# A change to a kernel

A Trainium2 kernel in Tile. Each change is traced through the code before it is run; then its result is given, and at the end why.

## The inputs

From the reference program:

~~~python
D_MODEL = 1024
BATCH = 1
SEQ = 512
DEPTH = 2
DEC_BATCH = 8
DEC_SEQ = 4
PAST_LEN = 1024
PAGE_SIZE = 128
HEAD_DIM = 64
SSM_HEAD_DIM = 64
SSM_HEADS = D_MODEL // SSM_HEAD_DIM
SSM_WIDTH = SSM_HEADS * SSM_HEAD_DIM
SSM_STATE = 128
SSM_GROUPS = 2
SSM_CHUNK = 128
CONV_K = 4
CONV_DIM = SSM_WIDTH + 2 * SSM_GROUPS * SSM_STATE
SWA_HEADS = D_MODEL // HEAD_DIM
SWA_KV_HEADS = 4
WINDOW = 128
FOX_HEADS = D_MODEL // HEAD_DIM
FOX_KV_HEADS = 4
FOX_Q_BLOCK = 128
FOX_FORGET_BIAS = 3.0
MEM_LEN = 256
XA_HEADS = 4
XA_HEAD_DIM = 128
XA_WIDTH = XA_HEADS * XA_HEAD_DIM
FFN_HIDDEN = ((8 * D_MODEL + 3 * 256 - 1) // (3 * 256)) * 256
N_EVEN = (DEPTH + 1) // 2
N_ODD = DEPTH // 2
EVEN_PROJ = SSM_WIDTH + CONV_DIM + SSM_HEADS + (SWA_HEADS + 2 * SWA_KV_HEADS) * HEAD_DIM
ODD_PROJ = (FOX_HEADS + 2 * FOX_KV_HEADS) * HEAD_DIM + FOX_HEADS
RMS_EPS = 1e-6
NEG_INF = -1e30
kernel_name = 'hybrid_ssd_swa_fox_step'
~~~

The reference program's inputs, by name, type and shape:

~~~text
x_prompt: float32 [1, 512, 1024]
x_sample: float32 [8, 4, 1024]
state_ssm: float32 [1, 8, 16, 64, 128]
state_conv: float32 [1, 8, 3, 1536]
cache_swa_k: float32 [1, 8, 128, 4, 64]
cache_swa_v: float32 [1, 8, 128, 4, 64]
cache_fox_k: float32 [1, 80, 128, 4, 64]
cache_fox_v: float32 [1, 80, 128, 4, 64]
cache_fox_logf: float32 [1, 80, 128, 16]
cache_mem_k: float32 [2, 8, 256, 4, 128]
cache_mem_v: float32 [2, 8, 256, 4, 128]
page_table: int32 [8, 8]
mem_prompt: float32 [1, 256, 1024]
norm_mix: float32 [2, 1024]
norm_xa: float32 [2, 1024]
norm_mem: float32 [2, 1024]
norm_ffn: float32 [2, 1024]
w_in_even: float32 [1, 1024, 4112]
conv_w: float32 [1, 4, 1536]
conv_b: float32 [1, 1536]
dt_bias: float32 [1, 16]
a_log: float32 [1, 16]
d_skip: float32 [1, 16]
ssm_norm: float32 [1, 1024]
swa_sink: float32 [1, 16]
w_out_even: float32 [1, 2048, 1024]
w_in_odd: float32 [1, 1024, 1552]
fox_fb: float32 [1, 16]
w_out_odd: float32 [1, 1024, 1024]
w_xq: float32 [2, 1024, 512]
w_xk: float32 [2, 1024, 512]
w_xv: float32 [2, 1024, 512]
w_xo: float32 [2, 512, 1024]
w_ffn_in: float32 [2, 1024, 5632]
w_ffn_out: float32 [2, 2816, 1024]
norm_final: float32 [1024]
~~~

## The kernel

This version passes the check below. Parts that the changes do not touch are left out, as marked.

~~~python
import numpy as np
from contextlib import ExitStack
import concourse.bacc as bacc
import concourse.bass as bass
import concourse.tile as tile
from concourse import mybir
from concourse.bass_utils import run_bass_kernel_spmd
F32 = mybir.dt.float32
F32R = mybir.dt.float32r
BF16 = mybir.dt.bfloat16
I32 = mybir.dt.int32
U32 = mybir.dt.uint32
# ... lines 13 to 15 left out
PSUM = bass.MemoryType.PSUM
P = 128
D = 1024
KD = 8
NPR = 512
NSM = 32
NT = NPR + NSM
NP = 640
# ... lines 24 to 32 left out
C_ID, C_U, C_L, C_ONE, C_SWA, C_MS, C_MN = 0, 128, 256, 384, 512, 768, 896
C_UB, C_LB, C_S4, C_BLK, C_OH, C_PW, C_END = 1024, 1056, 1088, 1120, 1128, 1144, 1145
G_MIX, G_XA, G_MEM, G_FFN, G_FIN, G_SSM = 0, 16, 32, 48, 64, 72
# ... lines 36 to 51 left out
    same = s[:, None] // 4 == s[None] // 4
# ... lines 53 to 70 left out
class Rows:
    def __init__(self, prompt, sample):
        self.a, self.b = prompt, sample
    def __getitem__(self, i):
        r, b, f = i if len(i) == 3 else (*i, slice(0, 256))
        return self.b[r, f] if isinstance(b, int) and b == 4 else self.a[r, b, f]
class Net:
# ... lines 78 to 84 stand in the diff
        self.wp = pool("weights")
        self.tiny = pool("tiny")
        self.ps = pool("psum", space=PSUM)
    def nm(self, s):
        self.n += 1
        return f"{s}_{self.n}"
    def H(self, name, dt=F32):
        return self.sp.tile([P, 4 * NT], dt, tag="H", bufs=14, name=self.nm(name))
# ... lines 93 to 95 left out
    def psum(self, tag, shape, name="ps"):
        bufs = {"tr": 3, "sc": 2, "tp": 2, "pv": 1}[tag]
        return self.ps.tile(shape, F32, tag=tag, bufs=bufs, name=self.nm(name))
    def ty(self, n, name="ty"):
        return self.tiny.tile([P, n], F32, tag=f"ty{n}", bufs=6, name=self.nm(name))
    def mm(self, out, lhsT, rhs, start, stop):
        self.nc.tensor.matmul(out, lhsT, rhs, start=start, stop=stop)
    def tr(self, out, in_, k=P):
# ... lines 104 to 121 left out
    def linear(self, get, ns, KT, xh, xl, evac, tail=0, lead=0, order=(0, 1)):
        for _ in self.linear_steps(get, ns, KT, xh, xl, evac, tail, lead, order):
            pass
    def linear_steps(self, get, ns, KT, xh, xl, evac, tail=0, lead=0, order=(0, 1)):
        def run(n, c, w):
            o, N = CH[c]
            ps = self.psum("tr", [P, 288])
            for k in range(KT):
                self.acc3(ps[:, 0:N], w[0][:, k], w[1][:, k], xh[k][:, o:o + N], xl[k][:, o:o + N],
                          k == 0, k == KT - 1)
            evac(n, c, ps[:, 0:N])
        ns = list(ns)
        groups = [ns[:lead]] if lead else []
        groups += [[n] for n in ns[lead:len(ns) - tail]]
        groups += [ns[len(ns) - tail:]] if tail else []
        for g in groups:
            ws = [get(n) for n in g]
            for c in order:
                for n, w in zip(g, ws):
                    run(n, c, w)
                    yield
    def pieces(self, dram, KT, w=128):
        return lambda n: self.wpiece(dram[n], KT, w)
    def pieces2(self, dram, KT):
        have = {}
        def get(n):
            if n % 2 == 0:
                have[n // 2] = self.wpiece(dram[n // 2], KT, 256)
            hi, lo = have[n // 2]
            s = slice(128 * (n % 2), 128 * (n % 2) + 128)
            return hi[:, :, s], lo[:, :, s]
        return get
# ... lines 154 to 160 stand in the diff
        st["col"] = self.pers.tile([P, 5], F32, tag="col", bufs=3, name=self.nm("col"))
        st["b"] = self.pers.tile([P, NT], F32, tag="rb", bufs=2, name=self.nm("rb"))
# ... lines 163 to 169 stand in the diff
        hh, ll = h[k][:, o:o + N], l[k][:, o:o + N]
        if g is None:
            i = nc.scalar.copy(hh, src)
            if self.hold is not None:
                self.after(i, self.hold)
# ... lines 175 to 202 left out
        self.nc.scalar.activation(src, src, AF.Copy, scale=self.par[:, G_FIN + k:G_FIN + k + 1])
    def rstd(self, acc, col, b, blocks, more=None):
# ... lines 205 to 207 left out
        ps = self.psum("tp", [P, 8])
# ... lines 209 to 224 left out
    def norm_end(self, st, c):
        lo, N = CH[c]
        bl = [(i, o, w) for i, (o, w) in enumerate(TB) if lo <= o < lo + N]
        st["pb"][c], st["sums"][c], st["pows"][c] = self.rstd(st["acc"], st["col"], st["b"], bl, st.get("more"))
    def x_evac(self, st):
# ... lines 230 to 236 stand in the diff
        nc = self.nc
        p = v.shape[0]
        a, s, q = (self.tiny.tile([P, 80], F32, tag="lp", bufs=4, name=self.nm("lp"))[0:p, 0:n] for _ in range(3))
        nc.vector.tensor_scalar(a, v, -1.0, None, ALU.mult)
        nc.vector.tensor_tensor(a, a, v, ALU.min)
        nc.scalar.activation(a, a, AF.Exp)
        nc.vector.tensor_scalar(s, a, 2.0, None, ALU.add)
# ... lines 244 to 251 left out
        nc, I = self.nc, self.I
# ... lines 253 to 262 left out
        self.S4, self.blk = c[:, C_S4:C_S4 + 32], c[:, C_BLK:C_BLK + 8]
# ... lines 264 to 273 left out
    def zero(self, ap):
        return self.after(self.nc.gpsimd.memset(ap, 0.0), self.last)
# ... lines 276 to 282 left out
    def first(self):
        nc, I = self.nc, self.I
        self.x = Big(self, "x")
        st = self.norm_begin(G_MIX)
        m0 = self.mark()
# ... lines 288 to 296 left out
        for c, (o, N) in enumerate(CH):
            acc = st["acc"][:, o:o + N]
# ... lines 299 to 310 left out
    def mark(self):
        return self.tc.tile_snap_priority()
    def ahead(self, mark, more=0):
        return self.tc.high_priority(self.tc.tile_snap_priority() - mark + more)
# ... lines 315 to 318 left out
    def after(self, ins, prev):
        self.tc.add_manual_dep(ins.ins, prev.ins.name,
                               mybir.DependencyInfo(mybir.DependencyClass.NoSync, mybir.DependencyReason.SCHED_ONLY), reason="slot")
        return ins
    def scale_evac(self, dst, b, f=None):
        def g(n, c, ps):
            o, N = CH[c]
            d = dst(n)[:, o:o + N]
            if f is None:
                self.last = self.nc.vector.tensor_tensor(d, ps, b[:, o:o + N], ALU.mult)
# ... lines 329 to 338 stand in the diff
        for r in range(2):
            a, b = slice(64 * r, 64 * r + 64), slice(64 - 64 * r, 128 - 64 * r)
            src = kT[a, :, 0:512]
# ... lines 342 to 355 left out
    def swa_prompt(self, q, K2, V, m):
        nc = self.nc
        for c in range(4):
# ... lines 359 to 363 left out
            for r in range(2):
                for i in (0, 2):
                    hd = 8 * m + 4 * r + i
                    sc = self.psum("sc", [P, 2, 256])
# ... lines 368 to 376 left out
                    pr = self.sw.tile([P, 2, 256], F32, tag="P", bufs=3, name=self.nm("pr"))
# ... lines 378 to 404 left out
        for b2 in range(2):
# ... lines 406 to 427 left out
    def swa_sample(self, q, kT, V, last):
        nc, I, O = self.nc, self.I, self.O
        KT = self.H("skT")[:, 0:2112].rearrange("p (m b k) -> p m b k", m=2, b=8)
# ... lines 431 to 441 left out
        Qb = self.sw.tile([P, 8, 2, 2, 4, 4], F32, tag="P", bufs=3, name=self.nm("Qb"))
        self.sample_q(q, Qb)
        sc, sn = self.psum("sc", [P, 4, 128]), self.psum("sc", [P, 4, 32])
# ... lines 445 to 455 left out
        mx, nm, den, es, rec = (self.ty(4) for _ in range(5))
# ... lines 457 to 460 left out
        nc.scalar.activation(es, nm, AF.Exp, bias=self.par[:, V_SR:V_SR + 1])
# ... lines 462 to 465 left out
        PTn = self.sw.tile([32, 4, 128], F32, tag="P", bufs=3, name=self.nm("PTn"))
# ... lines 467 to 478 left out
    def even(self, st, nxt, fill):
        nc, tc, I, O = self.nc, self.tc, self.I, self.O
        with ExitStack() as es:
            ev = es.enter_context(tc.tile_pool(name="even", bufs=1))
            kT = ev.tile([P, 2, NT], F32, name="kT")
            V = ev.tile([P, 5, 256], F32, name="V")
            BC = self.H("BC").rearrange("p (k t) -> p k t", k=4)
            dt = ev.tile([P, 5, 16], F32, name="dt")
            dtA = ev.tile([P, 5, 16], F32, name="dtA")
# ... lines 488 to 510 left out
            q, xs, zs = Big(self, "q"), Big(self, "xs"), Big(self, "zs")
# ... lines 512 to 515 left out
            with tc.tile_pool(name="swa", bufs=1) as self.sw, tc.tile_pool(name="conv", bufs=1) as cv:
# ... lines 517 to 522 left out
                    t = cv.tile([P, 572], F32, tag="cy", bufs=2, name=self.nm("zt"))[:, 0:N]
                    nc.scalar.activation(t, z, AF.Tanh, scale=4.0)
                    self.last = nc.vector.scalar_tensor_tensor(z, t, 1.0, z, ALU.add, ALU.mult)
                m0 = self.mark()
# ... lines 527 to 537 left out
            with tc.tile_pool(name="ssm", bufs=1) as sm:
                oh, ol = Big(self, "oh", F32R), Big(self, "ol", F32R)
                for c in range(2):
                    o, N = CH[c]
                    for j in range(8):
                        last = self.split(oh, ol, q[j][:, o:o + N], j, o, N)
                self.x_load(I["x"], last)
                def att_evac(n, c, ps):
# ... lines 546 to 562 stand in the diff
                    o, N = CH[c]
                    x = self.x[n][:, o:o + N]
                    t = self.pers.tile([P, 288], F32, tag="sq", bufs=2, name=self.nm("oe"))[:, 0:N]
# ... lines 566 to 572 stand in the diff
        stt = cv.tile([P, 12, 8, 3], F32, name="cstate")
        nc.scalar.dma_start(stt, I["conv_state"])
# ... lines 575 to 591 left out
            y = cv.tile([P, 572], F32, tag="cy", bufs=2, name=self.nm("cy"))
# ... lines 593 to 604 left out
    def ssm(self, xs, BC, dt, dtA, sm):
        nc, I, O = self.nc, self.I, self.O
# ... lines 607 to 615 left out
        sel = sm.tile([P, 8, 2, 64], F32R, name="sel")
        oh = sm.tile([P, 16], F32R, name="ohs")
# ... lines 618 to 620 left out
        self.after(nc.vector.tensor_copy(sel, self.cst[:, C_OH:C_OH + 16].rearrange("p (j r) -> p j r", r=2).unsqueeze(3).to_broadcast([P, 8, 2, 64])), self.last)
        hs_ = self.H("hst")
        h, csT, ecsT = hs_[:, 0:1024], hs_[0:16, 1024:1536], hs_[0:16, 1536:2048]
        ps = self.psum("tp", [P, 512])
        for c in range(4):
            self.mm(ps[0:16, 128 * c:128 * c + 128], dA(c), U, True, True)
        nc.vector.tensor_copy(csT, ps[0:16])
# ... lines 628 to 634 stand in the diff
        self.mm(ps[:, 0], L, d4, True, True)
        self.mm(ps[:, 1], ones, d4, True, True)
        self.mm(ps[:, 2], U, d4, True, True)
# ... lines 638 to 643 stand in the diff
            xx = self.H("xdt")[:, 0:2048].rearrange("p (s h x) -> p s h x", s=2, h=16)
            xdt, xw = xx[:, 0], xx[:, 1]
            Bt = sm.tile([P, 2, 128], F32, tag="Bt", bufs=1, name=self.nm("Bt"))
            CBm = sm.tile([P, 2, 128], F32, tag="CBm", bufs=1, name=self.nm("CBm"))
# ... lines 648 to 654 left out
            for g in range(2):
# ... lines 656 to 659 left out
                hs = slice(8 * g, 8 * g + 8)
                nc.vector.tensor_tensor(xdt[:, hs], ps, dt[:, c, hs].unsqueeze(2).to_broadcast([P, 8, 64]), ALU.mult)
                nc.gpsimd.tensor_tensor(xw[:, hs], xdt[:, hs], wend[:, c, hs].unsqueeze(2).to_broadcast([P, 8, 64]), ALU.mult)
            for g in range(2):
                sct = []
                for f in range(2):
                    h0 = 8 * g + 4 * f
                    sp = self.psum("sc", [P, 512])
# ... lines 668 to 677 stand in the diff
                pi = self.psum("pv", [P, 4, 128])
                for j in range(4):
                    for r in range(2):
                        hh = 2 * j + r
                        self.mm(pi[64 * r:64 * r + 64, j], xdt[:, 8 * g + hh], sct[hh // 4][:, hh % 4], True, True)
# ... lines 683 to 686 left out
                if c:
                    pe = self.psum("sc", [P, 4, 128])
                    pb = self.psum("tp", [P, 4, 128])
                    for j in range(4):
                        jj = 4 * g + j
# ... lines 692 to 698 left out
                pu = self.psum("sc", [P, 512])
                self.mm(pu, Bt[:, g], xw[:, 8 * g:8 * g + 8].rearrange("p a b -> p (a b)"), True, True)
                hg = h[:, 512 * g:512 * g + 512]
                if c:
                    h3 = hg.rearrange("p (a b) -> p a b", b=64)
                    nc.gpsimd.tensor_tensor(h3, h3, eend[:, c, 8 * g:8 * g + 8].unsqueeze(2).to_broadcast([P, 8, 64]), ALU.mult)
# ... lines 705 to 710 stand in the diff
        o, N = CH[c]
        for j in range(8):
            y = xs[j][:, o:o + N]
            self.last = nc.vector.scalar_tensor_tensor(y, zs[j][:, o:o + N], 4.0, y, ALU.mult, ALU.mult)
            self.norm_tile(yn, y, j, c)
    def ssm_sample(self, xs, BC, dt, dtA, sm):
        B = lambda g: BC[:, g]
        C = lambda g: BC[:, 2 + g]
        nc, I, O = self.nc, self.I, self.O
        ident, ones, Ub, Lb = self.ident, self.ones, self.Ub, self.Lb
        tok = slice(512, 544)
        dts, dA = dt[0:32, 4], dtA[0:32, 4]
        wend = sm.tile([32, 16], F32, name="swend")
# ... lines 724 to 733 stand in the diff
        nc.gpsimd.tensor_copy(U4, Ub.unsqueeze(1).to_broadcast([32, 4, 32]))
        self.mm(ps[:, 1, 0:16], U4.rearrange("p a b -> p (a b)"), dA, True, True)
        self.mm(ps[:, 2], ones[0:32], dAb.rearrange("p b h -> p (b h)"), True, True)
# ... lines 737 to 743 stand in the diff
            ps = self.psum("tp", [P, 8, 64])
            pf = ps.rearrange("p a b -> p (a b)")
            for j in range(4):
                self.tr(pf[0:32, 128 * j:128 * j + 128], xs[4 * g + j][:, tok])
            hs = slice(8 * g, 8 * g + 8)
            nc.vector.tensor_tensor(xdt[:, hs], ps[0:32], dts[:, hs].unsqueeze(2).to_broadcast([32, 8, 64]), ALU.mult)
            nc.gpsimd.tensor_tensor(xw[:, hs], xdt[:, hs], wend[:, hs].unsqueeze(2).to_broadcast([32, 8, 64]), ALU.mult)
        ps = self.psum("tp", [P, 4, 128])
        CBs = sm.tile([32, 2, 32], F32, name="CBs")
        B4 = sm.tile([P, 2, 128], F32, name="B4")
        gate = None
        Bh = sm.tile([32, 2, 128], F32R, name="Bh")
        xf = xw.rearrange("p h x -> p (h x)")
        for a in (32, 96):
            gate = nc.scalar.copy(X4[a:a + 32], xf)
# ... lines 759 to 761 left out
        for g in range(2):
            self.tr(ps[0:32, 2 + g], B(g)[:, tok])
        nc.vector.tensor_tensor(CBs, ps[0:32, 0:2, 0:32], Ub.unsqueeze(1).to_broadcast([32, 2, 32]), ALU.mult)
        nc.scalar.copy(Bh, ps[0:32, 2:4])
        for a in (0, 32):
            nc.scalar.copy(B4[a:a + 32], Bh.bitcast(F32))
            nc.vector.tensor_tensor(B4[64 + a:96 + a], ps[0:32, 2:4], Bh.bitcast(F32), ALU.subtract)
        nc.gpsimd.memset(Cm, 0.0)
# ... lines 770 to 775 stand in the diff
        self.mm(sp[0:32], Lb, R.rearrange("p h t -> p (h t)"), True, True)
        E = sm.tile([32, 16, 32], F32, tag="t2E", bufs=3, name=self.nm("sE"))
        nc.scalar.activation(E.rearrange("p h t -> p (h t)"), sp[0:32], AF.Exp)
# ... lines 779 to 793 stand in the diff
                pu = self.psum("tp", [P, 512])
                self.mm(pu, Bm[:, g], X4[:, 512 * g:512 * g + 512], True, True)
                hg = hb[:, 512 * g:512 * g + 512]
                h3 = hg.rearrange("p (a b) -> p a b", b=64)
# ... lines 798 to 811 stand in the diff
    def odd(self, st, nxt, fill):
# ... lines 813 to 821 stand in the diff
            for i, (o, w) in enumerate(TB):
                ps = self.psum("tr", [P, 288])
# ... lines 824 to 830 left out
                nc.vector.tensor_scalar(V[0:w, i], ps[0:w, 0:256], cc, None, ALU.mult)
# ... lines 832 to 837 stand in the diff
            nc.sync.dma_start(O["p_fox_k"], kT[:, :, 0:512])
            nc.sync.dma_start(O["s_fox_k"], kT[:, :, 512:544])
            nc.sync.dma_start(O["p_fox_v"], V[:, 0:4])
# ... lines 841 to 851 stand in the diff
                o = 384 - 128 * c
                self.mm(ps[0:16], lf[:, c], strip[:, o:o + 512], c == 0, c == 3)
            nc.scalar.activation(cum, ps[0:16], AF.Copy, scale=-1.0)
            self.zero(ncum.bitcast(F32))
            nc.vector.tensor_copy(ncum[0:16], cum)
            nc.vector.tensor_tensor(ncx, cum, ncum[0:16].bitcast(F32), ALU.subtract)
            nc.vector.tensor_copy(ncum[32:48], ncx)
            q = Big(self, "q1")
# ... lines 860 to 868 stand in the diff
                self.banks = ['sc']
                f = self.linear_steps(wq, range(4, 8), KD, xh, xl, qe)
                heads = 0
                for c in range(4):
                    for _ in self.fox_prompt(q, K2, V, ncum, oh16, fx, 0, c):
                        heads += 1
                        if heads % 4 == 0:
                            next(f, None)
                for _ in f:
                    pass
# ... lines 879 to 885 stand in the diff
                        heads += 1
                        if heads % 4 == 0:
                            next(f, None)
                for _ in smp:
                    pass
                for _ in f:
                    pass
                self.hold, self.whold = self.pvs[6], self.pvs[6]
                oh, ol = Big(self, "oh1", F32R), Big(self, "ol1", F32R)
                for c in range(2):
                    o, N = CH[c]
                    for j in range(8):
                        last = self.split(oh, ol, q[j][:, o:o + N], j, o, N)
                self.x_load(self.xd, last)
                self.cross_keys(1, last)
                st2 = nxt()
# ... lines 902 to 904 left out
    def fox_prompt(self, q, K2, V, ncum, oh16, fx, m, c, at=(), smp=None):
        nc = self.nc
        if True:
# ... lines 908 to 911 left out
            for r in range(2):
                for i in range(4):
# ... lines 914 to 916 left out
                    sc = self.bank([P, 512])
# ... lines 918 to 923 left out
                    pr = fx.tile([P, 512], F32, tag="P", bufs=3, name=self.nm("pr"))
# ... lines 925 to 940 left out
    def fox_bias(self, fx, last):
        nc, I = self.nc, self.I
        pg = fx.tile([64, 1], I32, name="pg")
        self.after(nc.scalar.dma_start(pg, I["page_col"]), last)
        lg = self.H("lg")[0:64, 0:2048]
        nc.gpsimd.indirect_dma_start(out=lg, out_offset=None, in_=I["fox_logf"],
                                     in_offset=bass.IndirectOffsetOnAxis(ap=pg.bitcast(U32), axis=0))
        ll = self.H("LTS")
        LT, suf = ll[:, 0:1024], ll[:, 1024:2048]
        L4 = LT.rearrange("p (g b h) -> p h b g", g=8, b=8)
        for u in range(2):
            tp = self.psum("tp", [P, 8, 64])
            for h in range(8):
                hh = 8 * u + h
                self.tr(tp[:, h], lg[:, 128 * hh:128 * hh + 128], 64)
            nc.scalar.copy(L4[:, 8 * u:8 * u + 8], tp.rearrange("p h (b g) -> p h b g", g=8))
        pt = self.psum("tp", [P, 8])
        for g in range(8):
            self.mm(pt[:, g:g + 1], LT[:, 128 * g:128 * g + 128], self.ones[:, 0:1], True, True)
        tot, late = (fx.tile([P, 8], F32, name=n) for n in ("tot", "late"))
        nc.vector.tensor_copy(tot, pt)
        self.after(nc.vector.memset(late, 0.0), last)
        for g in range(6, -1, -1):
            nc.vector.tensor_tensor(late[:, g:g + 1], late[:, g + 1:g + 2], tot[:, g + 1:g + 2], ALU.add)
        for u in range(2):
            tp = self.psum("tp", [P, 4, 128])
            for g in range(4):
                x = 4 * u + g
                self.mm(tp[:, g], LT[:, 128 * x:128 * x + 128], self.L, True, True)
            sv = suf[:, 512 * u:512 * u + 512].rearrange("p (g k) -> p g k", g=4)
            nc.vector.tensor_tensor(sv, tp, late[:, 4 * u:4 * u + 4].unsqueeze(2).to_broadcast([P, 4, 128]), ALU.add)
        S = self.H("S", F32R)[:, 0:2048].rearrange("p (s k) -> p s k", s=2)
        for r in range(2):
# ... lines 974 to 991 stand in the diff
            kv = []
            tab = fx.tile([1, 16], I32, tag="tab", bufs=2, name=self.nm("tab"))
            self.after(nc.sync.dma_start(tab, I["pages"][:, 16 * G:16 * G + 16]), gate)
            for b2 in range(2):
                t = [self.H("kv")[:, 0:2048].rearrange("p (g x) -> p g x", g=4) for _ in range(2)]
# ... lines 997 to 1001 left out
            sc = [self.psum("sc", [P, 4, 128]), self.psum("sc", [P, 4, 128])]
            sn = self.psum("tp", [P, 32])
            for u in range(2):
                self.mm(sc[u].rearrange("p a b -> p (a b)"), sel[:, 128 * (G % 2):128 * (G % 2) + 128], S[:, G // 2, 512 * u:512 * u + 512], True, False)
                for b2 in range(2):
                    for m in range(2):
                        a = 64 * b2 + 32 * m
                        lq = Qb[:, 2 * G + b2, m].rearrange("p r i t -> p (r i t)")
                        self.mm(sc[u][a:a + 32], lq, kv[b2][u][:, :, 128 * m:128 * m + 128], False, True)
            for b2 in range(2):
# ... lines 1012 to 1018 stand in the diff
            pr = wk[:, 0:1056]
            gate = nc.vector.tensor_tensor(pr[:, 1024:1056], sn, c[:, C_MN + 32 * G:C_MN + 32 * G + 32], ALU.add)
            yield
            mx, nm, den, d1, rec = self.ty(3), self.ty(1), self.ty(3), self.ty(1), self.ty(1)
            for u in range(2):
                nc.vector.tensor_reduce(mx[:, u:u + 1], sc[u].rearrange("p a b -> p (a b)"), AX.X, ALU.max)
# ... lines 1025 to 1051 left out
    def mem_begin(self, l):
        nc = self.nc
        raw = self.H("mem")[:, 0:2048].rearrange("p (k t) -> p k t", k=KD)
        for k in range(0, KD, 2):
            d = nc.sync.dma_start(raw[:, k:k + 2], self.I["mem"][:, k:k + 2])
            self.after(d, self.last)
        mh, ml = (self.H(n, F32R)[:, 0:2048].rearrange("p (k t) -> p k t", k=KD) for n in ("memh", "meml"))
        mh, ml = [mh[:, k] for k in range(KD)], [ml[:, k] for k in range(KD)]
        first = l == 0
        if first:
            self.mcol = self.keep(5)
            self.mb = self.keep(256)
            acc = self.pers.tile([P, NT], F32, tag="acc", bufs=1, name="macc")[:, 0:256]
        for k in range(KD):
            g = self.par[:, G_MEM + 8 * l + k:G_MEM + 8 * l + k + 1]
            self.split(mh, ml, raw[:, k], k, 0, 256, g)
            if first:
                self.square_acc(acc, raw[:, k], k, 256)
        if first:
            self.rstd(acc, self.mcol, self.mb, [(0, 0, 128), (1, 128, 128)])
        return mh, ml
    def mem_k(self, l, m, mk):
        nc = self.nc
        for n in range(4):
            hi, lo = self.wpiece(self.I["wxk"][l, n], KD, 128)
            ps = self.psum("tr", [P, 288])
            for k in range(KD):
                self.acc3(ps[:, 0:256], hi[:, k], lo[:, k], m[0][k], m[1][k], k == 0, k == KD - 1)
            nc.vector.tensor_tensor(mk[:, n], ps[:, 0:256], self.mb, ALU.mult)
            yield
        nc.sync.dma_start(self.O["p_mem_k"][l], mk)
    def mem_v(self, l, m, mv):
        nc = self.nc
        ps = [self.psum("tr", [P, 512]), self.psum("tr", [P, 512])]
        for kp in range(4):
            hi, lo = self.wpiece(self.I["wxv"][l, kp], 2, 512)
            for k2 in range(2):
                k = 2 * kp + k2
                for b in range(2):
                    a, c = (t[k][:, 128 * b:128 * b + 128] for t in m)
                    self.mm(ps[b], a, hi[:, k2], k == 0, False)
                    self.mm(ps[b], c, hi[:, k2], False, False)
                    self.mm(ps[b], a, lo[:, k2], False, k == KD - 1)
            yield
        for b in range(2):
            nc.vector.tensor_scalar(mv[:, b], ps[b], self.mcol[:, b:b + 1], None, ALU.mult)
        nc.sync.dma_start(self.O["p_mem_v"][l], mv)
    def cross(self, l, st, nxt, mk, mv):
        nc, tc, I = self.nc, self.tc, self.I
        with tc.tile_pool(name=f"xa{l}", bufs=1) as xa:
            q = self.H("xq").rearrange("p (k t) -> p k t", k=4)
            oh3, ol3 = (self.H(n, F32R).rearrange("p (k t) -> p k t", k=4) for n in ("xoh", "xol"))
            oh, ol = [oh3[:, k] for k in range(4)], [ol3[:, k] for k in range(4)]
            qe = self.scale_evac(lambda n: q[:, n], st["b"])
            wq = self.pieces(I["wxq"][l], KD)
            for h in range(2):
                self.linear(wq, [h], KD, st["h"], st["l"], qe)
                if h == 0:
                    t = xa.tile([P, 2, 4, 256], F32, name=self.nm("xk"))
                    self.after(nc.sync.dma_start(t, I["mem_k"][l][:, 6:8]), self.last)
                    self.xk.append(t)
# ... lines 1113 to 1128 stand in the diff
                self.mm(sc[:, b], q[:, h, o:o + 128], mk[:, h], True, True)
            mx, nm, den, rec = (self.ty(2) for _ in range(4))
            nc.vector.tensor_reduce(mx, sc, AX.X, ALU.max)
            nc.vector.tensor_scalar(nm, mx, -XSCALE, None, ALU.mult)
            pr = xa.tile([P, 2, 256], F32, tag="P", bufs=3, name=self.nm("xpr"))
            for b in range(2):
                nc.scalar.activation(pr[:, b], sc[:, b], AF.Exp, bias=nm[:, b:b + 1], scale=XSCALE, accum_out=den[:, b:b + 1])
            nc.vector.reciprocal(rec, den)
            tp = self.psum("tp", [P, 2, 2, 128])
            for b in range(2):
                nc.vector.tensor_scalar(pr[:, b], pr[:, b], rec[:, b:b + 1], None, ALU.mult)
                for kb in range(2):
                    self.tr(tp[:, kb, b], pr[:, b, 128 * kb:128 * kb + 128])
            PT = xa.tile([P, 2, 256], F32, tag="PT", bufs=2, name=self.nm("xPT"))
            (nc.scalar.copy if c2 else nc.vector.tensor_copy)(PT, tp.rearrange("p k b t -> p k (b t)"))
            pv = self.psum("pv", [P, 256])
            for kb in range(2):
                self.mm(pv, mv[:, kb, 128 * h:128 * h + 128], PT[:, kb], kb == 0, kb == 1)
            self.split(oh, ol, pv, h, 256 * c2, 256)
# ... lines 1148 to 1153 left out
    def cross_sample(self, l, q, oh, ol, xa):
        nc, I = self.nc, self.I
# ... lines 1156 to 1162 left out
        sc = self.psum("sc", [P, 256])
        KT, VC = self.xk, []
        for u in range(4):
# ... lines 1166 to 1175 stand in the diff
        nc.vector.tensor_reduce(mx, sc, AX.X, ALU.max)
        nc.vector.tensor_scalar(nm, mx, -XSCALE, None, ALU.mult)
        pr = wk[:, 512:768]
        nc.scalar.activation(pr, sc, AF.Exp, bias=nm, scale=XSCALE, accum_out=den)
# ... lines 1180 to 1182 left out
        for kb in range(2):
            self.tr(tp[:, kb], pr[:, 128 * kb:128 * kb + 128])
# ... lines 1185 to 1187 left out
        for b2 in range(2):
# ... lines 1189 to 1198 stand in the diff
        nc.scalar.copy(Osb, pv)
        tp = self.psum("tp", [P, 4, 128])
        for h in range(4):
            self.tr(tp[:, h], Osb[:, 128 * h:128 * h + 128])
# ... lines 1203 to 1209 left out
    def ffn(self, l, st, nxt):
        nc, tc, I = self.nc, self.tc, self.I
        with tc.tile_pool(name=f"ffn{l}", bufs=1) as fp:
# ... lines 1213 to 1238 left out
            def add(n, c, ps):
# ... lines 1240 to 1242 left out
            h0 = inner(0)
# ... lines 1244 to 1247 left out
            st2 = nxt()
            outer(2, *h2, self.x_evac(st2), 3, (1, 0) if l else (0, 1))
        return st2
    def run(self):
        nc = self.nc
        self.setup()
        dram = self.ctx.enter_context(self.tc.tile_pool(name="dram", bufs=1, space=bass.MemoryType.DRAM))
        self.xd = dram.tile([P, KD, NT], F32, name="xd")
        def memory(l):
# ... lines 1257 to 1277 stand in the diff
                for m in range(2):
# ... lines 1279 to 1293 left out
def layout(i):
# ... lines 1295 to 1301 left out
    row = lambda v: np.broadcast_to(v[None], (P, v.size))
# ... lines 1303 to 1310 left out
    def pieces(w, kt, n):
        K, N = w.shape
        a = w.reshape(K // P // kt, kt, P, N // n, n).transpose(0, 3, 2, 1, 4)
        return c(a.reshape(-1, P, kt * n))
# ... lines 1315 to 1323 left out
    q, k, v, fg = np.split(w, np.cumsum([1024, 256, 256]), axis=1)
# ... lines 1325 to 1366 left out
    I = {n: nc.dram_tensor(n, a.shape, mybir.dt.from_np(a.dtype), kind="ExternalInput").ap() for n, a in arrays.items()}
# ... lines 1368 to 1376 left out
~~~

## The check

Each version is built for the chip and then run in the instruction-level simulator with its race detector on. The run must end, and the outputs must be finite and agree with the reference within bounds. A version can fail by a data race, a semaphore race, a deadlock, NaN or inf, wrong values, a read of memory that it has not written, or a refusal by the build. The simulator fills memory that was never written with NaN and refuses most reads of bytes that still belong to an earlier tile. Tile gives a tile its slot at its first write; tiles of one tag take their slots in the order in which the code first writes them, while other ready work may be reordered; a deadlock over slots is found when the kernel is built.

## Change 1, to the kernel above

~~~diff
--- before.py
+++ after.py
@@ -78,7 +78,7 @@
     def __init__(self, nc, tc, ctx, I, O):
         self.nc, self.tc, self.ctx, self.I, self.O = nc, tc, ctx, I, O
         self.n = self.turn = 0
-        self.hold = self.whold = None
+        self.hold = self.whold = self.last = None
         pool = lambda name, **k: ctx.enter_context(tc.tile_pool(name=name, bufs=1, **k))
         self.pers = pool("pers")
         self.sp = pool("slots")
@@ -154,7 +154,9 @@
     def norm_begin(self, gcol, split=True):
         st = {"g": gcol, "pb": {}, "sums": {}, "pows": {}}
         st["acc"] = self.pers.tile([P, NP], F32, tag="acc", bufs=1, name=self.nm("acc"))
-        self.nc.gpsimd.memset(st["acc"][:, NT:NP], 0.0)
+        z = self.nc.gpsimd.memset(st["acc"][:, NT:NP], 0.0)
+        if self.last is not None:
+            self.after(z, self.last)
         if split:
             st["h"] = Big(self, "xh", F32R)
             st["l"] = Big(self, "xl", F32R)
@@ -163,7 +165,7 @@
         return st
     def norm_last(self):
         self.lastsq = self.pers.tile([P, 384], F32, name="lastsq")
-        self.nc.gpsimd.memset(self.lastsq[:, 256:384], 0.0)
+        self.zero(self.lastsq[:, 256:384])
         return self.norm_begin(G_FIN, split=False)
     def split(self, h, l, src, k, o, N, g=None):
         nc = self.nc
@@ -230,7 +232,7 @@
         def f(n, c, ps):
             o, N = CH[c]
             x = self.x[n][:, o:o + N]
-            self.nc.vector.tensor_tensor(x, x, ps, ALU.add)
+            self.last = self.nc.vector.tensor_tensor(x, x, ps, ALU.add)
             self.norm_tile(st, x, n, c)
         return f
     def log1pexp(self, v, out, n):
@@ -329,10 +331,6 @@
             else:
                 self.last = self.nc.vector.scalar_tensor_tensor(d, ps, f, b[:, o:o + N], ALU.mult, ALU.mult)
         return g
-    def key_rows(self, pool):
-        t = pool.tile([P, 4 * NT], F32, name=self.nm("kv"))
-        b = pool.tile([P, 256], F32, name=self.nm("vs"))
-        return t[:, 0:2 * NT].rearrange("p (n t) -> p n t", n=2), Rows(t[:, 2 * NT:2 * NT + 1024].rearrange("p (b f) -> p b f", b=4), b)
     def stack_k(self, kT):
         nc = self.nc
         kh, kl = (self.H(n, F32R)[:, 0:2048].rearrange("p (m r t) -> p m r t", m=2, r=2) for n in ("kh", "kl"))
@@ -546,17 +544,23 @@
                     o, N = CH[c]
                     x = self.x[n][:, o:o + N]
                     nc.vector.tensor_tensor(x, x, ps, ALU.add)
-                m0 = self.mark()
-                self.linear(self.pieces(I["wo_e"][0], KD), range(8), KD, oh, ol, att_evac)
-                with self.ahead(m0):
-                    self.ssm(xs, BC, dt, dtA, sm)
-                m0 = self.mark()
-                fill()
-                with self.ahead(m0):
-                    self.ssm_sample(xs, BC, dt, dtA, sm)
-                yn = self.norm_begin(G_SSM)
-                self.gate(0, xs, zs, yn)
-                self.gate(1, xs, zs, yn)
+                def fills():
+                    yield from self.linear_steps(self.pieces(I["wo_e"][0], KD), range(8), KD, oh, ol, att_evac)
+                    yield from fill()
+                f = fills()
+                yn = {}
+                def gates():
+                    yn.update(self.norm_begin(G_SSM))
+                    self.gate(0, xs, zs, yn)
+                    yield
+                    self.gate(1, xs, zs, yn)
+                steps = {"f": f, "s": self.ssm(xs, BC, dt, dtA, sm), "p": self.ssm_sample(xs, BC, dt, dtA, sm),
+                         "g": gates()}
+                for a in 'sffsffsffsffsffsffpppsffsffppfpfpfgfpfpfgpppppfff':
+                    next(steps[a], None)
+                for a in "spgf":
+                    for _ in steps[a]:
+                        pass
                 self.cross_keys(0, self.last)
                 st2 = nxt()
                 def ssm_evac(n, c, ps):
@@ -566,7 +570,7 @@
                     nc.vector.tensor_tensor(t, ps, yn["b"][:, o:o + N], ALU.mult)
                     nc.vector.tensor_tensor(x, x, t, ALU.add)
                     self.norm_tile(st2, x, n, c)
-                self.linear(self.pieces(I["wo_e"][1], KD), range(8), KD, yn["h"], yn["l"], ssm_evac, tail=2)
+                self.linear(self.pieces(I["wo_e"][1], KD), range(8), KD, yn["h"], yn["l"], ssm_evac, tail=2, lead=3)
             return st2
     def conv(self, st, xs, BC, craw, cv):
         nc, I = self.nc, self.I
@@ -628,7 +632,7 @@
         nc.scalar.activation(ecsT, csT, AF.Exp)
         parts(cs2, csT)
         parts(ecs2, ecsT)
-        wend, eend, ncs = (sm.tile([P, 4, 16], F32, name=n) for n in ("wend", "eend", "ncs"))
+        wend, eend, ncs, pcs = (sm.tile([P, 4, 16], F32, name=n) for n in ("wend", "eend", "ncs", "pcs"))
         ps = self.psum("tp", [P, 4, 64])
         fl = lambda t: t.rearrange("p c h -> p (c h)")
         d4 = fl(dtA[:, 0:4])
@@ -638,6 +642,7 @@
         nc.scalar.activation(fl(wend), ps[:, 0], AF.Exp)
         nc.scalar.activation(fl(eend), ps[:, 1], AF.Exp)
         nc.vector.tensor_scalar(fl(ncs), ps[:, 2], -1.0, None, ALU.mult)
+        nc.vector.tensor_copy(fl(pcs), ps[:, 2])
         for c in range(4):
             o = 128 * c
             tok = slice(o, o + 128)
@@ -668,10 +673,14 @@
                     E = T2("E", 3)
                     for e in range(4):
                         self.mm(sp[:, 128 * e:128 * e + 128], oh[:, h0 + e:h0 + e + 1].to_broadcast([P, P]), cs2[:, tok], True, True)
+                    act = f == 1
                     for e in range(4):
                         x = slice(128 * e, 128 * e + 128)
-                        nc.vector.tensor_scalar(E[:, x], sp[:, x], ncs[:, c, h0 + e:h0 + e + 1], 0.0, ALU.add, ALU.min)
-                    nc.scalar.activation(E, E, AF.Exp)
+                        if act:
+                            nc.scalar.activation(E[:, x], sp[:, x], AF.Relu, bias=pcs[:, c, h0 + e:h0 + e + 1], scale=-1.0)
+                        else:
+                            nc.vector.tensor_scalar(E[:, x], sp[:, x], ncs[:, c, h0 + e:h0 + e + 1], 0.0, ALU.add, ALU.min)
+                    nc.scalar.activation(E, E, AF.Exp, scale=-1.0 if act else 1.0)
                     E4 = E.rearrange("p (h t) -> p h t", h=4)
                     nc.gpsimd.tensor_tensor(E4, E4, CBm[:, g].unsqueeze(1).to_broadcast([P, 4, 128]), ALU.mult)
                     sct.append(E4)
@@ -705,6 +714,7 @@
                     nc.vector.tensor_tensor(hg, hg, pu, ALU.add)
                 else:
                     nc.vector.tensor_copy(hg, pu)
+                yield
         nc.sync.dma_start(O["p_ssm"], h)
     def gate(self, c, xs, zs, yn):
         nc = self.nc
@@ -724,10 +734,10 @@
         ecs = sm.tile([P, 16], F32, name="secs")
         cy = self.H("CmYi")
         Cm = cy[:, 0:512].rearrange("p (g b t) -> p g b t", g=2, b=8)
-        Yi = cy[:, 512:1536].rearrange("p (h x) -> p h x", h=16)
-        een = cy[:, 1536:1664].rearrange("p (b h) -> p b h", b=8)
-        dAb = cy[0:32, 1664:1792].rearrange("p (b h) -> p b h", b=8)
-        U4 = cy[0:32, 1792:1920].rearrange("p (j t) -> p j t", j=4)
+        Yi = cy[:, 512:1024].rearrange("p (h x) -> p h x", h=8)
+        een = cy[:, 1024:1152].rearrange("p (b h) -> p b h", b=8)
+        dAb = cy[0:32, 1152:1280].rearrange("p (b h) -> p b h", b=8)
+        U4 = cy[0:32, 1280:1408].rearrange("p (j t) -> p j t", j=4)
         nc.vector.tensor_tensor(dAb, dA.unsqueeze(1).to_broadcast([32, 8, 16]), self.blk[0:32].unsqueeze(2).to_broadcast([32, 8, 16]), ALU.mult)
         ps = self.psum("tp", [P, 4, 128])
         self.mm(ps[0:32, 0, 0:16], Lb, dA, True, True)
@@ -737,7 +747,8 @@
         nc.scalar.activation(wend, ps[0:32, 0, 0:16], AF.Exp)
         nc.scalar.activation(ecs, ps[:, 1, 0:16], AF.Exp)
         nc.scalar.activation(een.rearrange("p b h -> p (b h)"), ps[:, 2], AF.Exp)
-        X4 = self.H("X4", F32R)[:, 0:1024]
+        yield
+        X4 = sm.tile([P, 1088], F32R, name="X4")[:, 0:1024]
         xx = sm.tile([64, 16, 64], F32, name="sxdt")
         xdt, xw = xx[0:32], xx[32:64]
         for g in range(2):
@@ -770,6 +781,7 @@
         for g in range(2):
             for b in range(8):
                 nc.gpsimd.tensor_copy(Cm[:, g, b, 4 * b:4 * b + 4], C(g)[:, 512 + 4 * b:516 + 4 * b])
+        yield
         R = sm.tile([32, 16, 32], F32, tag="t2E", bufs=3, name=self.nm("sR"))
         nc.vector.tensor_tensor(R, Ub.unsqueeze(1).to_broadcast([32, 16, 32]), dA.unsqueeze(2).to_broadcast([32, 16, 32]), ALU.mult)
         sp = self.psum("sc", [P, 512])
@@ -779,15 +791,16 @@
         for g in range(2):
             hs = slice(8 * g, 8 * g + 8)
             nc.vector.tensor_tensor(E[:, hs], E[:, hs], CBs[:, g].unsqueeze(1).to_broadcast([32, 8, 32]), ALU.mult)
-        pi = [self.psum("sc", [P, 512]), self.psum("sc", [P, 512])]
-        for b in [0, 4, 1, 5, 2, 6, 3, 7]:
-            if b < 4:
+        yield
+        pi = self.psum("sc", [P, 512])
+        for b in range(8):
+            if b % 2 == 0:
                 pair = self.H("hb")
-            hb = pair[:, 0:1024] if b < 4 else pair[:, 1024:2048]
+            hb = pair[:, 1024 * (b % 2):1024 * (b % 2) + 1024]
             self.after(nc.sync.dma_start(hb, I["state"][:, b]), gate)
-            a = 32 * (b % 4)
             for g in range(2):
-                self.mm(pi[g][a:a + 32], Cm[:, g, b], hb[:, 512 * g:512 * g + 512], b < 4, b >= 4)
+                a = 64 * g + 32 * (b % 2)
+                self.mm(pi[a:a + 32], Cm[:, g, b], hb[:, 512 * g:512 * g + 512], b < 2, b > 5)
             Bm = sm.tile([P, 2, 128], F32R, tag="Bm", bufs=2, name=self.nm("Bm"))
             nc.vector.tensor_scalar(Bm, B4, self.blk[:, b:b + 1], None, ALU.mult)
             for g in range(2):
@@ -798,14 +811,16 @@
                 nc.gpsimd.tensor_tensor(h3, h3, een[:, b, 8 * g:8 * g + 8].unsqueeze(2).to_broadcast([P, 8, 64]), ALU.mult)
                 nc.vector.tensor_tensor(hg, hg, pu, ALU.add)
             nc.sync.dma_start(O["s_ssm"][:, b], hb)
+            yield
         for g in range(2):
-            hs = slice(8 * g, 8 * g + 8)
-            nc.vector.tensor_tensor(Yi[:, hs], pi[g].rearrange("p (a b) -> p a b", b=64), ecs[:, hs].unsqueeze(2).to_broadcast([P, 8, 64]), ALU.mult)
+            a = slice(64 * g, 64 * g + 64)
+            nc.vector.tensor_tensor(Yi[a], pi[a].rearrange("p (a b) -> p a b", b=64), ecs[a, 8 * g:8 * g + 8].unsqueeze(2).to_broadcast([64, 8, 64]), ALU.mult)
         py = self.psum("pv", [P, 8, 32])
         for j in range(8):
             for r in range(2):
                 self.mm(py[64 * r:64 * r + 64, j], xdt[:, 2 * j + r], E[:, 2 * j + r], True, False)
-            self.mm(py[:, j], Yi[:, 2 * j:2 * j + 2].rearrange("p a b -> p (a b)"), self.S4, False, True)
+            a, i = slice(64 * (j // 4), 64 * (j // 4) + 64), 2 * (j % 4)
+            self.mm(py[:, j], Yi[a, i:i + 2].rearrange("p a b -> p (a b)"), self.S4[a], False, True)
         for j in range(8):
             x = xs[j][:, tok]
             nc.vector.scalar_tensor_tensor(x, x, self.par[:, V_D + j:V_D + j + 1], py[:, j], ALU.mult, ALU.add)
@@ -813,9 +828,12 @@
         nc, tc, I, O = self.nc, self.tc, self.I, self.O
         with ExitStack() as es:
             ev = es.enter_context(tc.tile_pool(name="odd", bufs=1))
-            kT, V = self.key_rows(ev)
-            lf = ev.tile([P, 5, 16], F32, name="lf")
-            fg = ev.tile([P, 5, 16], F32, name="fg")
+            kT = self.H("kT")[:, 0:2 * NT].rearrange("p (n t) -> p n t", n=2)
+            t = ev.tile([P, 4 * NT], F32, name="odd")
+            V = Rows(t[:, 0:1024].rearrange("p (b f) -> p b f", b=4), t[:, 1024:1280])
+            kTs = t[:, 1280:1344].rearrange("p (n t) -> p n t", n=2)
+            Qb = t[:, 1344:1856].rearrange("p (b m r i t) -> p b m r i t", b=8, m=2, r=2, i=4)
+            lf, fg = (t[:, o:o + 80].rearrange("p (a b) -> p a b", b=16) for o in (1856, 1936))
             xh, xl = st["h"], st["l"]
             wv = [self.wpiece(I["wd_v"][i], 4, 272) for i in range(2)]
             self.zero(fg)
@@ -832,6 +850,7 @@
                 nc.vector.scalar_tensor_tensor(fg[0:w, i], ps[0:w, 256:272], cc, self.par[0:w, V_FB:V_FB + 16], ALU.mult, ALU.add)
             self.linear(self.pieces(I["wd_k"], KD), range(2), KD, xh, xl, self.scale_evac(lambda n: kT[:, n], st["b"]))
             klast = self.last
+            nc.gpsimd.tensor_copy(kTs, kT[:, :, 512:544])
             fgf, lff = fg.rearrange("p a b -> p (a b)"), lf.rearrange("p a b -> p (a b)")
             self.log1pexp(fgf, lff, 80)
             nc.vector.scalar_tensor_tensor(lff, fgf, 0.0, lff, ALU.min, ALU.subtract)
@@ -841,11 +860,11 @@
             nc.sync.dma_start(O["s_fox_v"], V[0:32, 4])
             nc.sync.dma_start(O["p_fox_logf"], lf[:, 0:4])
             nc.sync.dma_start(O["s_fox_logf"], lf[0:32, 4])
-            ncum = ev.tile([P, 512], F32R, name="ncum")
+            tr = ev.tile([P, 784], F32R, name="oddr")
+            ncum, self.fsel, oh16 = tr[:, 0:512], tr[:, 512:768], tr[:, 768:784]
             cw = self.H("cumw")
             strip, cum, ncx = cw[:, 0:896], cw[0:16, 896:1408], cw[0:16, 1408:1920]
             self.after(nc.scalar.dma_start(strip, I["strip"]), self.last)
-            oh16 = ev.tile([P, 16], F32R, name="oh16")
             self.after(nc.vector.tensor_copy(oh16, self.cst[:, C_OH:C_OH + 16]), self.last)
             ps = self.psum("tp", [P, 512])
             for c in range(4):
@@ -860,9 +879,9 @@
             qe = self.scale_evac(lambda n: q[n], st["b"], 0.125)
             wq = self.pieces(I["wd_q"], KD)
             with tc.tile_pool(name="fox", bufs=1) as fx:
-                S, sel = self.fox_bias(fx, klast)
                 self.pvs = []
                 K2 = self.stack_k(kT)
+                S, sel = self.fox_bias(fx, klast)
                 self.linear(wq, range(4), KD, xh, xl, qe)
                 self.take(q)
                 m0 = self.mark()
@@ -879,7 +898,7 @@
                 self.banks = ['sc', 'sc', 'tr']
                 f = fill()
                 next(f)
-                smp = self.fox_sample(q, kT, V, lf, fx, S, sel)
+                smp = self.fox_sample(q, kTs, Qb, V, lf, fx, S, sel)
                 heads = 0
                 for c in range(4):
                     for _ in self.fox_prompt(q, K2, V, ncum, oh16, fx, 1, c, [0, 2, 4, 6], smp):
@@ -974,18 +993,17 @@
             a, b = slice(64 * r, 64 * r + 64), slice(64 - 64 * r, 128 - 64 * r)
             nc.scalar.copy(S[a, r], suf[a])
             nc.vector.tensor_tensor(S[b, r], suf[a], S[a, r].bitcast(F32), ALU.subtract)
-        sel = fx.tile([P, 64, 4], F32R, name="fsel")
+        sel = self.fsel.rearrange("p (a t) -> p a t", t=4)
         i2 = self.ident[:, 0:64].unsqueeze(2).to_broadcast([P, 64, 4]), self.ident[:, 64:128].unsqueeze(2).to_broadcast([P, 64, 4])
         self.after(nc.vector.tensor_tensor(sel, i2[0], i2[1], ALU.add), last)
         return S, sel.rearrange("p a t -> p (a t)")
-    def fox_sample(self, q, kT, V, lf, fx, S, sel):
+    def fox_sample(self, q, kTs, Qb, V, lf, fx, S, sel):
         nc, I = self.nc, self.I
         c = self.cst
         ncs = fx.tile([32, 16, 4], F32, name="ncs")
         tp = self.psum("tp", [P, 16])
         self.mm(tp[0:32], self.Ub, lf[0:32, 4], True, True)
         nc.vector.tensor_scalar(ncs, tp[0:32].unsqueeze(2).to_broadcast([32, 16, 4]), -1.0, None, ALU.mult)
-        Qb = fx.tile([P, 8, 2, 2, 4, 4], F32, name="Qb1")
         gate = self.last
         self.sample_q(q, Qb)
         for G in range(4):
@@ -1012,7 +1030,7 @@
                 for m in range(2):
                     a = 64 * b2 + 32 * m
                     lq = Qb[:, 2 * G + b2, m].rearrange("p r i t -> p (r i t)")
-                    self.mm(sn[a:a + 32], lq, kT[:, m, 512:544], True, False)
+                    self.mm(sn[a:a + 32], lq, kTs[:, m], True, False)
                 a = 64 * b2
                 self.mm(sn[a:a + 64], ncs.rearrange("p h t -> p (h t)"), self.ident[0:32, 0:32], False, True)
             wk = self.H("spr")
@@ -1113,16 +1131,18 @@
                 self.cross_head(q, oh, ol, xa, h, mk, mv)
             self.linear(wq, [2, 3], KD, st["h"], st["l"], qe)
             smp = self.cross_sample(l, q, oh3, ol3, xa)
-            next(smp)
-            self.cross_head(q, oh, ol, xa, 2, mk, mv)
             next(smp, None)
-            self.cross_head(q, oh, ol, xa, 3, mk, mv)
+            self.cross_head(q, oh, ol, xa, 2, mk, mv, [0])
+            self.cross_head(q, oh, ol, xa, 3, mk, mv, [0])
+            self.cross_head(q, oh, ol, xa, 2, mk, mv, [1])
+            self.cross_head(q, oh, ol, xa, 3, mk, mv, [1])
+            next(smp, None)
             st2 = nxt()
-            self.linear(self.pieces2(I["wxo"][l], 4), range(8), 4, oh, ol, self.x_evac(st2), tail=4)
+            self.linear(self.pieces2(I["wxo"][l], 4), range(8), 4, oh, ol, self.x_evac(st2), tail=4, lead=2)
         return st2
-    def cross_head(self, q, oh, ol, xa, h, mk, mv):
-        nc = self.nc
-        for c2 in range(2):
+    def cross_head(self, q, oh, ol, xa, h, mk, mv, halves=(0, 1)):
+        nc = self.nc
+        for c2 in halves:
             sc = self.psum("sc", [P, 2, 256])
             for b in range(2):
                 o = 256 * c2 + 128 * b
@@ -1166,10 +1186,10 @@
             t = self.H("xv")[:, 0:2048].rearrange("p (b k f) -> p b k f", b=2, k=2)
             self.after(nc.sync.dma_start(t, I["mem_v"][l][:, 2 * u:2 * u + 2]), self.last)
             VC.append(t)
-        for jj in range(4):
-            for b2 in range(2):
-                b = 2 * jj + b2
-                for h in range(4):
+        for b2 in range(2):
+            for h in range(4):
+                for jj in range(4):
+                    b = 2 * jj + b2
                     self.mm(sc[32 * jj:32 * jj + 32], Qz[:, b, h].rearrange("p x h t -> p (x h t)"), KT[b // 2][:, b % 2, h],
                             b2 == 0 and h == 0, b2 == 1 and h == 3)
         mx, nm, den, rec = (self.ty(1) for _ in range(4))
@@ -1189,10 +1209,10 @@
             nc.vector.tensor_copy(PT[:, b2, :, :, b2], tpv[:, :, :, b2])
         yield
         pv = self.psum("sc", [P, 512])
-        for jj in range(4):
-            for b2 in range(2):
-                b = 2 * jj + b2
-                for kb in range(2):
+        for b2 in range(2):
+            for kb in range(2):
+                for jj in range(4):
+                    b = 2 * jj + b2
                     self.mm(pv[32 * jj:32 * jj + 32], PT[:, b2, kb, jj].rearrange("p x r -> p (x r)"), VC[b // 2][:, b % 2, kb],
                             b2 == 0 and kb == 0, b2 == 1 and kb == 1)
         Osb = wk[:, 0:512]
@@ -1257,21 +1277,13 @@
             t = self.H("mkv")
             self.mk, self.mv = t[:, 0:1024].rearrange("p (h k) -> p h k", h=4), t[:, 1024:2048].rearrange("p (b f) -> p b f", b=2)
             nc.gpsimd.memset(t[:, 0:1], 0.0)
-            return self.mem_begin(l)
-        def memory0():
-            m = memory(0)
-            for _ in self.mem_k(0, m, self.mk):
-                pass
-            for _ in self.mem_v(0, m, self.mv):
-                pass
-        def memory1():
-            m = memory(1)
-            yield from self.mem_k(1, m, self.mk)
-            yield from self.mem_v(1, m, self.mv)
+            m = self.mem_begin(l)
+            yield from self.mem_k(l, m, self.mk)
+            yield from self.mem_v(l, m, self.mv)
         st = self.first()
         for l in range(2):
             nx = lambda: self.norm_begin(G_XA + 8 * l)
-            st = self.odd(st, nx, memory1) if l else self.even(st, nx, memory0)
+            st = (self.odd if l else self.even)(st, nx, lambda: memory(l))
             st = self.cross(l, st, lambda: self.norm_begin(G_FFN + 8 * l), self.mk, self.mv)
             st = self.ffn(l, st, lambda: self.norm_begin(G_MIX + 8) if l == 0 else self.norm_last())
             if l == 0:
~~~

### Trace

1. Hunks, in order.
- `self.last = None` is initialised. `norm_begin` and `norm_last` place their gpsimd memsets after `self.last`. `x_evac` sets it.
- `key_rows` is removed.
- `even`: `ssm`, `ssm_sample`, `fill` and the gates become generators driven by a string. `wo_e[1]` gets `lead=3`.
- `ssm`: new `pcs`, a Relu path for f == 1, one yield per g.
- `ssm_sample`: `Yi` halves to 512 columns, `X4` moves to `sm`, `pi` becomes one bank, yields are added, and `py` uses 64-row operands.
- `odd`: `kT` goes to tag H; `V`, `kTs`, `Qb`, `lf`, `fg` are packed in one tile, `ncum`, `fsel`, `oh16` in another. `stack_k` moves before `fox_bias`.
- `cross`: heads 2 and 3 are split in halves, `lead=2`.
- `cross_sample`: loops reordered. `run`: `memory` is a generator.

2. `self.last`. Does `after` ever see None? `norm_begin` guards it with `if self.last is not None`. `norm_last` calls `zero`, but only as the `nxt` of the second `ffn`, long after `scale_evac` and `x_evac` have set it. No use of `key_rows` remains in the printed lines. Closed.

3. The driver string: `'sffsffsffsffsffsffpppsffsffppfpfpfgfpfpfgpppppfff'`. Split up: six `sff`, `ppp`, two `sff`, `pp`, `fpfpf`, `g`, `fpfpf`, `g`, `ppppp`, `fff`.

Generator s: `yield` per g inside `for c in range(4)` gives 8 yields, and the string holds 8 s. The eighth stops after c=3, g=1, so all prompt chunks are emitted before any g. Only `nc.sync.dma_start(O["p_ssm"], h)` is left for the drain.

Generator f: `linear_steps` over `range(8)` with two chunks gives 16 yields. Twelve f, then four more, finish them. The 17th f enters `fill()`: `mem_begin` completely, then the first `mem_k` piece. `macc` (tag "acc", bufs=1) is thus finished in code order before the first g writes the next "acc" tile. Closed.

4. Generator p. Yields: after `een` (1), after the `Cm` copies (2), after `E` times `CBs` (3), then one per b after `nc.sync.dma_start(O["s_ssm"][:, b], hb)`, b=0..7 (4 to 11). The twelfth `next` runs `Yi`, `py` and the final `xs` update. The left-out lines of this function are unchanged and it was called as a plain function, so they add no yield.

Which p comes before which g? Before the first g: 3 + 2 + 2 = 7, so b=3 is done. Before the second g: 9, so b=5 is done. After it, five p: b=6, b=7, then the tail at p12.

5. Does a gate need what p12 writes? The tail is `x = xs[j][:, tok]` with `tok = slice(512, 544)` and `nc.vector.scalar_tensor_tensor(x, x, self.par[:, V_D + j:V_D + j + 1], py[:, j], ALU.mult, ALU.add)`. The gate is `y = xs[j][:, o:o + N]`, then `self.last = nc.vector.scalar_tensor_tensor(y, zs[j][:, o:o + N], 4.0, y, ALU.mult, ALU.mult)` and `self.norm_tile(yn, y, j, c)`.

The table `CH` is left out. However, gates 0 and 1 are the only ones, and the second norm must cover all 544 tokens, since `ssm_evac` runs over both chunks. Whichever chunk holds 512..543, its gate is emitted at the first or second g, before p12. The previous code called `ssm_sample` before both gates.

So for the sample tokens the gate reads `xs` straight from the convolution, without the D factor and without `py`. It stores the gated value in place, and `norm_tile` puts it into `yn["h"]`, `yn["l"]` and the sums. p12 then updates `xs` with nobody left to read it. Tile tracks dependencies in the order traced, so it faithfully orders p12's write after the gate's read. No race results, only stale data: finite values that go through `wo_e[1]` into the sample residual stream. This holds on every schedule.

6. Would a slot deadlock over tag H (14) stop it earlier, in the build? At the first g, `yn` wants four slots (two `Big`). Which holders cannot be released without later H tiles? `x`, `xs` two each, `mkv` one, and `CmYi` one, since its release waits for p12, which needs the later `hb` pairs: six. Four for `yn` make 10, and a following `hb` pair 11. `hst` waits only for its DMA, `memh`/`meml` only for the rest of `mem_k` and `mem_v`, `zs` only for the gates' multiplies, and the earlier pairs for their own stores. None of these need `yn`. `x_load` and `Big` are left out, so the slot counts are inferred; no cycle shows.

7. `pi` in one bank: `a = 64 * g + 32 * (b % 2)`. Quadrant (g=0, even b) gets b=0,2,4,6, with start at b=0 (`b < 2`) and stop at 6 (`b > 5`). Odd b starts at 1 and stops at 7. The zero region is bank × quadrant, so each start clears only its own quadrant. `Yi[a]` with `ecs[a, ...]` and `self.S4[a]` sums two 32-row groups per g, which matches.

8. `py`: for j=4..7, `xdt` and `E` sit on partitions 0..31 while `Yi[a, ...]` and `S4[a]` sit on 64..127, both writing one bank. The Trainium skill's PSUM page says different row tiles may not access one bank at the same time, and software must keep them apart. It measured the collision within one tiling mode; here the tiles have 32 and 64 rows. So this is a possible bank conflict, not a certain one.

9. Relu path: `exp(-relu(pcs - sp))` equals `exp(min(sp - pcs, 0))`, and `pcs` is written before the loop. This is right.

10. `odd`: `lf`, `fg` end at 2016 of 2176; `Qb` has 8·2·2·4·4 = 512 columns; `kTs` is copied after the `linear` that fills `kT`; `oddr` is 512+256+16 = 784. All fit. The `cross_sample` reorder: each jj quadrant still starts at b2=0, h=0 and stops at b2=1, h=3. The `pv` loop behaves alike.

11. Forecast. The gate over the sample tokens precedes `ssm_sample`'s final write in the traced order, certain on every schedule, and the sample outputs will be off. The row-tile conflict in `py` is possible and ranks second; a slot deadlock ranks third. The expected result is finite but wrong values.

Verdict before the run: it gives wrong values (chance of passing: 5 in 100).

### Result

The version failed with a data race.

~~~text
PsumBankConflict: PSUM bank conflict (core 0): PE WRITE(ps_777_5044) and the earlier PE WRITE(ps_777_5044) both use PSUM bank 7, partitions 0-31, and nothing orders them: the earlier instruction is PE instruction #2802 and engine PE is only synchronized with PE instructions through #2791. PSUM collision: two Tensor Engine matmuls from different row tiles (stationary operands at SBUF partitions 0 and 64, tiling mode 64x128) write the same PSUM bank quadrant (partitions 0-127 and 0-127) without ordering. The PE array runs different row tiles of one tiling mode concurrently; on trn2 this is NRT error 1004 (PSUM_COLLISION) at 4 or more fp32 columns per matmul and silently wrong sums at 1-2 columns.
Prior Instruction I-5056 :  PE Matmult out=[dt.float32@ps_777_5044_set+96:[[256, 128], [1, 32]]] in=[dt.float32@room_70_set+1088:[[2176, 64], [1, 32]], dt.float32@CmYi_644_4262_set+896:[[2176, 64], [1, 128]]] start_tensor_calc=False stop_tensor_calc=True tile_size=(64, 128) tile_position=(0, 0) 
Current Instruction I-5059 :  PE Matmult wait:S[DVE_49]>=675 out=[dt.float32@ps_777_5044_set+128:[[256, 128], [1, 32]]] in=[dt.float32@room_70_set+140352:[[2176, 64], [1, 32]], dt.float32@CmYi_644_4262_set+139776:[[2176, 64], [1, 128]]] start_tensor_calc=False stop_tensor_calc=True tile_size=(64, 128) tile_position=(64, 0) 
~~~

## Trying a fix

The fault is in the lines of step 8: I-5056 (offset 96, j=3) and I-5059 (offset 128, j=4) write `py` in bank 7 from rows 0 and 64. A half-masked `S4` restores full-height matmuls. The stale second gate of step 5 is mended as well, before it can show.

~~~diff
--- before.py
+++ after.py
@@ -557,5 +557,5 @@
                 steps = {"f": f, "s": self.ssm(xs, BC, dt, dtA, sm), "p": self.ssm_sample(xs, BC, dt, dtA, sm),
                          "g": gates()}
-                for a in 'sffsffsffsffsffsffpppsffsffppfpfpfgfpfpfgpppppfff':
+                for a in 'sffsffsffsffsffsffpppsffsffppfpfpfgfpfpfpppppgfff':
                     next(steps[a], None)
                 for a in "spgf":
@@ -778,4 +778,9 @@
             nc.scalar.copy(B4[a:a + 32], Bh.bitcast(F32))
             nc.vector.tensor_tensor(B4[64 + a:96 + a], ps[0:32, 2:4], Bh.bitcast(F32), ALU.subtract)
+        S4g = cy[:, 1408:1472].rearrange("p (g t) -> p g t", g=2)
+        nc.vector.memset(S4g, 0.0)
+        for g in range(2):
+            a = slice(64 * g, 64 * g + 64)
+            nc.vector.tensor_copy(S4g[a, g], self.S4[a])
         nc.gpsimd.memset(Cm, 0.0)
         for g in range(2):
@@ -820,6 +825,6 @@
             for r in range(2):
                 self.mm(py[64 * r:64 * r + 64, j], xdt[:, 2 * j + r], E[:, 2 * j + r], True, False)
-            a, i = slice(64 * (j // 4), 64 * (j // 4) + 64), 2 * (j % 4)
-            self.mm(py[:, j], Yi[a, i:i + 2].rearrange("p a b -> p (a b)"), self.S4[a], False, True)
+            i = 2 * (j % 4)
+            self.mm(py[:, j], Yi[:, i:i + 2].rearrange("p a b -> p (a b)"), S4g[:, j // 4], False, True)
         for j in range(8):
             x = xs[j][:, tok]
~~~

All eight `Yi` matmuls now span 128 rows, as before the change, and zeros in `S4g` drop the other group's finite rows. `S4g` ends at column 1472 of 2176 in `CmYi`, so it takes no new space. The second g now follows p12. The first g stays early, which is right only if `CH[0]` ends before token 512, as is likely. A further hidden fault or a slot cycle remains the smaller risk. Chance of passing: 80 in 100.

The patched version passed the check.

The passing run confirms that full-height `Yi` matmuls clear the row-tile conflict; it was not run on a chip. The patch cures the fault and keeps the one-bank `pi`, giving up the second gate's place before the last two `b`. That move was not tested alone, so step 5's fault is not proven. The early first g rests on a guess at the left-out `CH`, which the pass supports: had that gate covered the sample tokens, it would still have read them before p12. Zeroing the unowned halves of a 16-slot `Yi` should also do.

## Why change 1 failed

The rule comes from the message and the PSUM page: row tiles of one tiling mode run concurrently, and two of them may not write one bank quadrant unordered. The first kernel's full-height `Yi` matmuls used one row tile, which protected them. A chip may be harmed: the page measured error 1004 at four or more columns. Whether the `xdt` matmuls between would keep the tiles apart there is not run.

The trace in hindsight. Step 8 came to the right lines but paired the wrong matmuls. It compared `xdt` on partitions 0..31 with `Yi[a, ...]` on 64..127 and concluded "here the tiles have 32 and 64 rows", so only a possible conflict. It did not compare `Yi` with itself across j=3 and j=4: same size, same `py` tile, which is the page's exact case. Step 11 then ranked it below step 5. For `Yi[a]`, step 7 checked only that the sums match, not the row position.

Step 5's count holds: p7 precedes the first g and p9 the second, while the `xs` update is p12. Stale sample values would likely have followed, but the first run stopped earlier and the patched version moved the second g after p12, so this is not run.

To carry over. When a matmul's contraction is cut to a partition slice that changes with the loop index, compare its matmuls with each other, successive ones of that same line first, and with the others that write the same bank: two start partitions of one tile size writing one PSUM bank quadrant are a row-tile collision unless something orders them.
